# A change to a kernel

A Trainium2 kernel in Tile. Each change is traced through the code before it is run; then its result is given, and at the end why.

## The inputs

From the reference program:

~~~python
D_MODEL = 1024
BATCH = 1
SEQ = 1024
DEPTH = 2
N_MIXERS = 2
HEAD_DIM = 64
N_Q_HEADS = D_MODEL // HEAD_DIM
N_KV_HEADS = N_Q_HEADS // 4
GROUP = N_Q_HEADS // N_KV_HEADS
Q_DIM = N_Q_HEADS * HEAD_DIM
KV_DIM = N_KV_HEADS * HEAD_DIM
QKV_DIM = Q_DIM + 2 * KV_DIM
WINDOW = 128
BLOCK = 128
ROT_DIM = HEAD_DIM // 4
ROPE_THETA = 500000.0
NEG_INF = -1e30
HGRN_DK = 128
HGRN_HEADS = D_MODEL // HGRN_DK
HGRN_DV = D_MODEL // HGRN_HEADS
CHUNK = 64
D_FF = 4 * D_MODEL
NORM_EPS = 1e-5
N_ATTN_LAYERS = (DEPTH + N_MIXERS - 1) // N_MIXERS
N_HGRN_LAYERS = DEPTH // N_MIXERS
kernel_name = "hybrid_swa_sink_hgrn2_sqrelu"
_drawn_inputs = setup_inputs
def setup_inputs(seed: int = 0) -> dict:
    key = jax.random.key(seed)
    ks = jax.random.split(key, 16)
    f32 = jnp.float32
    def nrm(k, shape, scale):
        return jax.random.normal(k, shape, f32) * scale
    x = jax.random.normal(ks[0], (BATCH, SEQ, D_MODEL), f32)
    positions = jnp.broadcast_to(jnp.arange(SEQ, dtype=jnp.int32)[None, :], (BATCH, SEQ))
    return {
        "x": x,
        "positions": positions,
        "mix_norm": 1.0 + nrm(ks[1], (DEPTH, D_MODEL), 0.02),
        "mlp_norm": 1.0 + nrm(ks[2], (DEPTH, D_MODEL), 0.02),
        "final_norm": 1.0 + nrm(ks[3], (D_MODEL,), 0.02),
        "attn_w_qkv": nrm(ks[4], (N_ATTN_LAYERS, D_MODEL, QKV_DIM), D_MODEL ** -0.5),
        "attn_b_qkv": nrm(ks[5], (N_ATTN_LAYERS, QKV_DIM), 0.02),
        "attn_sinks": nrm(ks[6], (N_ATTN_LAYERS, N_Q_HEADS), 0.5),
        "attn_w_o": nrm(ks[7], (N_ATTN_LAYERS, Q_DIM, D_MODEL), Q_DIM ** -0.5),
        "hgrn_w_in": nrm(ks[8], (N_HGRN_LAYERS, D_MODEL, 4 * D_MODEL), D_MODEL ** -0.5),
        "hgrn_g_norm": 1.0 + nrm(ks[9], (N_HGRN_LAYERS, HGRN_HEADS * HGRN_DV), 0.02),
        "hgrn_w_o": nrm(ks[10], (N_HGRN_LAYERS, HGRN_HEADS * HGRN_DV, D_MODEL), D_MODEL ** -0.5),
        "hgrn_lower_bounds": nrm(ks[11], (DEPTH, HGRN_HEADS * HGRN_DK), 0.1),
        "mlp_w_up": nrm(ks[12], (DEPTH, D_MODEL, D_FF), D_MODEL ** -0.5),
        "mlp_w_down": nrm(ks[13], (DEPTH, D_FF, D_MODEL), D_FF ** -0.5),
    }
def setup_inputs(seed=0):
    import zlib
    import numpy as np
    out = dict(_drawn_inputs(seed))
    spreads = {}
    factors = {'mix_norm': 4.24,
     'final_norm': 8.943,
     'attn_sinks': 37.87,
     'hgrn_g_norm': 22.663,
     'hgrn_lower_bounds': 8.0,
     'mlp_norm': 5.717}
    for name, (base, spread) in spreads.items():
        noise = np.random.default_rng([zlib.crc32(name.encode()), seed]).standard_normal(out[name].shape)
        drawn = base * np.exp(spread * noise) if base else spread * noise
        out[name] = __import__('jax').numpy.asarray(drawn.astype(out[name].dtype))
    for name, factor in factors.items():
        out[name] = (out[name] * factor).astype(out[name].dtype)
    return out
~~~

## The kernel

This version passes the check below. Parts that the changes do not touch are left out, as marked.

~~~python
import heapq
from contextlib import ExitStack
import numpy as np
import concourse.bass as bass
import concourse.tile as tile
from concourse import mybir
from concourse.masks import make_identity
F32 = mybir.dt.float32
F32R = mybir.dt.float32r
I32 = mybir.dt.int32
AF = mybir.ActivationFunctionType
ALU = mybir.AluOpType
AX = mybir.AxisListType
P = 128
T = 1024
D = 1024
KT = D // P
NH = 2
TH = T // NH
FF = 4096
MT = FF // P
EPS = 1e-5
N_PAR = 8 * KT
NHQ = 16
NG = 4
HD = 64
ROT = 16
NBLK = T // P
BPH = NBLK // NH
NEG = -1e30
INV_FREQ = [float(v) for v in np.float32(500000.0) ** (-np.arange(0, ROT, 2, dtype=np.float32) / np.float32(ROT))]
MAGIC = 12582912.0
TWO_PI = (6.28125, 2029.0 / 2**20, 2 * np.pi - 6.28125 - 2029.0 / 2**20)
PI_DOWN = float(np.float32(3.1415925))
BUFS = {"a": 57, "t": 9, "m": 5, "x": 2, "s": 4, "sm": 8, "wr": 2, "wh": 5, "wl": 5, "p": 3, "q": 5}
CH = 64
LEVELS = 6
K_SPANS = ((-1, 3), (2, 6), (5, 8))
class View:
    def __init__(self, buf, steps=(), part=None):
        self.buf, self.steps, self.part = buf, steps, part
    def _then(self, *step):
        return View(self.buf, self.steps + (step,), self.part)
    def only(self, *parts):
        return View(self.buf, self.steps, parts)
    def __getitem__(self, key):
        return self._then("__getitem__", (key,), {})
    def bitcast(self, dt):
        return self._then("bitcast", (dt,), {})
    def unsqueeze(self, axis):
        return self._then("unsqueeze", (axis,), {})
    def to_broadcast(self, shape):
        return self._then("to_broadcast", (shape,), {})
    def rearrange(self, pattern, **kw):
        return self._then("rearrange", (pattern,), kw)
    def place(self):
        ap = self.buf.handle()
        for name, args, kw in self.steps:
            ap = getattr(ap, name)(*args, **kw)
        return ap
class Buf:
    def __init__(self, pool, bufs, shape, dtype, tag, name):
        self.pool, self.bufs, self.shape, self.dtype, self.tag, self.name = pool, bufs, shape, dtype, tag, name
        self.tile = None
        self.writer, self.readers = {}, {}
        self.uses = 0
        self.freed = 0.0
    def keys(self, part):
        return set(self.writer) | set(self.readers) if part is None else {*part, None}
    def conflicts(self, part, writes):
        for k in self.keys(part):
            if k in self.writer:
                yield self.writer[k]
            if writes:
                yield from self.readers.get(k, ())
    def note(self, op, part, writes):
        if not writes:
            for k in part or (None,):
                self.readers.setdefault(k, []).append(op)
        elif part is None:
            self.writer, self.readers = {None: op}, {}
        else:
            for k in part:
                self.writer[k], self.readers[k] = op, []
    def handle(self):
        if self.tile is None:
            self.tile = self.pool.tile(self.shape, self.dtype, tag=self.tag, name=self.name, bufs=self.bufs)
        return self.tile
def place(v):
    return v.place() if isinstance(v, View) else v
class Op:
    __slots__ = ("ways", "tail", "bufs", "first", "wait", "ready", "after", "rank", "engine")
LATENCY = 180.0
WEIGH = 1.0
LEAD = 100
EVACUATE = 100
PLAIN = 2
HK = KT // 2
class Schedule:
    def __init__(self):
        self.ops, self.tags, self.lead = [], {}, 0
    def tile(self, pool, bufs, shape, dtype, tag, name):
        return View(Buf(pool, bufs, shape, dtype, tag, name))
    def add(self, ways, outs, ins, tail=0.0):
        op = Op()
        op.ways, op.tail, op.engine = ways, tail, None
        lead = self.lead
        if any(isinstance(v, View) and v.buf.tag == "p" for v in ins):
            lead = max(lead, EVACUATE)
        op.rank, op.ready, op.after, op.first = (len(self.ops) - lead, len(self.ops)), 0.0, [], []
        before, op.bufs = set(), set()
        for views, writes in ((ins, False), (outs, True)):
            for v in views:
                if isinstance(v, View):
                    op.bufs.add(v.buf)
                    before.update(v.buf.conflicts(v.part, writes))
        for views, writes in ((ins, False), (outs, True)):
            for v in views:
                if isinstance(v, View):
                    v.buf.note(op, v.part, writes)
        before.discard(op)
        for b in op.bufs:
            if b.uses == 0:
                op.first.append(b)
                self.tags.setdefault((id(b.pool), b.tag), []).append(b)
            b.uses += 1
        op.wait = len(before) + len(op.first)
        for o in before:
            o.after.append(op)
        for b in op.first:
            b.opener = op
        self.ops.append(op)
    def order(self):
        free_at, pending, ready, done = {}, {}, {}, []
        slots, queue = {}, {}
        for key, bufs in self.tags.items():
            slots[key] = [0.0] * bufs[0].bufs
            queue[key] = list(reversed(bufs))
        def met(op, t):
            op.ready = max(op.ready, t)
            op.wait -= 1
            if op.wait == 0:
                for e in op.ways:
                    heapq.heappush(pending.setdefault(e, []), (op.ready, op.rank, op))
        def give(key):
            while queue[key] and slots[key]:
                met(queue[key].pop().opener, heapq.heappop(slots[key]))
        for op in self.ops:
            if op.wait == 0:
                for e in op.ways:
                    heapq.heappush(pending.setdefault(e, []), (0.0, op.rank, op))
        for key in self.tags:
            give(key)
        def better_elsewhere(op, e, t):
            waiting = sum(o.ways[e][1] for _, o in ready[e] if not o.engine and len(o.ways) == 1)
            for other, (_, cost) in op.ways.items():
                if other != e:
                    ahead = sum(o.ways[other][1] for r, o in ready.get(other, ()) if r < op.rank and not o.engine)
                    if max(t, free_at.get(other, 0.0)) + ahead + cost < t + op.ways[e][1] + WEIGH * waiting:
                        return True
            return False
        while True:
            best = None
            for e in set(pending) | set(ready):
                p, r = pending.setdefault(e, []), ready.setdefault(e, [])
                t = free_at.get(e, 0.0)
                while p and p[0][2].engine:
                    heapq.heappop(p)
                while r and r[0][1].engine:
                    heapq.heappop(r)
                if not r:
                    if not p:
                        continue
                    t = max(t, p[0][0])
# ... lines 175 to 194 left out
            if op is None:
                free_at[e] = t + 50.0
                continue
            op.engine, cost = e, op.ways[e][1]
            free_at[e] = t + cost
            end = t + cost + op.tail
            done.append(op)
            for o in op.after:
                met(o, end + (LATENCY if e not in o.ways else 0.0))
            for b in op.bufs:
                b.uses -= 1
                b.freed = max(b.freed, end)
                if b.uses == 0:
                    key = (id(b.pool), b.tag)
                    heapq.heappush(slots[key], b.freed + LATENCY)
                    give(key)
        assert len(done) == len(self.ops)
        return done
    def issue(self):
        for op in self.order():
            op.ways[op.engine][0]()
class Net:
    def __init__(self, ctx, tc, io):
        self.nc, self.io = tc.nc, io
        self.s = Schedule()
        self.n = 0
        self.x = None
        self.pool = ctx.enter_context(tc.tile_pool(name="sb", bufs=1))
        self.pp = ctx.enter_context(tc.tile_pool(name="ps", bufs=1, space=bass.MemoryType.PSUM))
        self.dram = ctx.enter_context(tc.tile_pool(name="dr", bufs=1, space=bass.MemoryType.DRAM))
        nc = self.nc
        self.par = self.const((P, N_PAR))
        self.dma(self.par, io["par"], 4 * P * N_PAR)
        self.ones = self.const((P, P))
        self.memset(self.ones, 1.0)
        self.mean = self.const((P, 1))
        self.memset(self.mean, 1.0 / D)
        self.eps = self.const((P, 1))
        self.memset(self.eps, EPS)
        zero = self.const((P, P))
        self.memset(zero, 0.0)
        self.ident = self.const((P, P))
        self.op("Pool", nc.gpsimd.affine_select, [self.ident], [zero], 300,
                self.ident, zero, [[-1, P]], ALU.not_equal, 1.0, base=0, channel_multiplier=1)
    def tile(self, tag, bufs, shape, dt, pool=None):
        self.n += 1
        return self.s.tile(pool or self.pool, bufs, list(shape), dt, tag, f"{tag}{self.n}")
    def const(self, shape, dt=F32):
        return self.tile(f"c{self.n}", 1, shape, dt)
    def a(self, dt=F32, shape=(P, TH)):
        return self.tile("a", BUFS["a"], shape, dt)
    def t(self, dt=F32, shape=(P, TH), tag="t"):
        return self.tile(tag, BUFS[tag], shape, dt)
    def psum(self, tag="p"):
        return self.tile(tag, BUFS[tag], (P, TH), F32, self.pp)
    def op(self, engine, fn, outs, ins, cost, *args, tail=0.0, **kw):
        self.s.add({engine: self.call(fn, *args, **kw) + (cost,)}, outs, ins, tail)
    def call(self, fn, *args, **kw):
        def issue():
            fn(*[place(a) for a in args], **{k: place(v) for k, v in kw.items()})
        return (issue,)
    def dma(self, out, in_, nbytes):
        self.op("SP", self.nc.sync.dma_start, [out], [in_], max(650.0, nbytes / 360.0), out, in_, tail=2000.0)
    def memset(self, out, value, e="DVE"):
        self.op(e, self.engine(e).memset, [out], [], 300, out, value)
    def engine(self, e):
        return self.nc.gpsimd if e == "Pool" else self.nc.vector
    def act(self, out, in_, func, n=TH, bias=None, scale=1.0, accum=None):
        kw, cost = {}, 110 + n * 0.83
        if bias is not None:
            kw["bias"] = bias
            cost += 95
        if not isinstance(scale, float):
            cost += 95
        if accum is not None:
            kw["accum_out"] = accum
            cost += 95
        self.op("ACT", self.nc.scalar.activation, [out] + [accum] * (accum is not None), [in_, bias, scale], cost,
                out, in_, func, scale=scale, **kw)
    def copy(self, out, in_, n=TH, engines=("ACT",), psum=True):
        ways = {"ACT": self.call(self.nc.scalar.copy, out, in_) + (110 + n * 0.83,)}
        ways["DVE"] = self.call(self.nc.vector.tensor_copy, out, in_) + (70 + n * (1.04 if psum else 0.52),)
        self.s.add({e: ways[e] for e in engines}, [out], [in_])
    def tt(self, e, out, x, y, alu, n=TH):
        cost = {"DVE": 70 + n * 1.04, "Pool": 190 + n * 1.9}
        engines = ("DVE", "Pool") if e == "any" else (e,)
        ways = {e: self.call(self.engine(e).tensor_tensor, out, x, y, alu) + (cost[e],) for e in engines}
        self.s.add(ways, [out], [x, y])
    def stt(self, out, x, scalar, y, op0, op1, n=TH):
        self.op("DVE", self.nc.vector.scalar_tensor_tensor, [out], [x, scalar, y], 70 + n * 1.04,
                out, x, scalar, y, op0, op1)
    def ts(self, e, out, x, s1, s2, op0, op1=None, n=TH, psum=False):
        cost = 70 + n * (1.04 if psum else 0.52) if e == "DVE" else 190 + n * 0.8
        rest = () if op1 is None else (op1,)
        self.op(e, self.engine(e).tensor_scalar, [out], [x, s1, s2], cost, out, x, s1, s2, op0, *rest)
    def mm(self, out, lhsT, rhs, start, stop, n=TH, rate=1.0, **kw):
        self.op("PE", self.nc.tensor.matmul, [out], [lhsT, rhs], n * rate / 2.4, out, lhsT, rhs, start=start, stop=stop, **kw)
    def mm3(self, out, w, x, start, stop, n=TH, **kw):
        (wh, wl), (xh, xl) = w, x
        self.mm(out, wh, xh, start, False, n, **kw)
        self.mm(out, wh, xl, False, False, n, **kw)
        self.mm(out, wl, xh, False, stop, n, **kw)
    def transpose(self, out, in_):
        self.op("PE", self.nc.tensor.transpose, [out], [in_, self.ident], 60, out, in_, self.ident)
    def gain(self, which, kt):
        return self.par[:, which * KT + kt : which * KT + kt + 1]
    def weight(self, src, lo="any"):
        self.s.lead = LEAD
        raw = self.tile("wr", BUFS["wr"], (P, 1024), F32)
        self.dma(raw, src, 4 * P * 1024)
        hi = self.tile("wh", BUFS["wh"], (P, 1024), F32R)
        wl = self.tile("wl", BUFS["wl"], (P, 1024), F32R)
        self.copy(hi, raw, 1024, ("ACT", "DVE"), False)
        self.tt(lo, wl, raw, hi.bitcast(F32), ALU.subtract, 1024)
        self.s.lead = 0
        return hi, wl
    def split(self, src):
        hi, lo = self.a(F32R), self.a(F32R)
        self.copy(hi, src, TH, ("ACT", "DVE"), False)
        self.tt("any", lo, src, hi.bitcast(F32), ALU.subtract)
        return hi, lo
    def load_x(self, halves=range(NH)):
        self.x = self.x or [[None] * NH for _ in range(KT)]
        for hf in halves:
            for kt in range(KT):
                self.x[kt][hf] = self.a()
                self.dma(self.x[kt][hf], self.io["x"][hf, kt], 4 * P * TH)
    def sum_squares(self, tiles, n=TH):
        acc = None
        for x in tiles:
            sq = self.t()[:, :n]
            self.act(sq, x, AF.Square, n)
            if acc is not None:
                self.tt("any", acc, acc, sq, ALU.add, n)
            acc = sq if acc is None else acc
        return acc
    def token_rstd(self, acc, inner=1.0, outer=1.0, n=TH):
        ps = self.psum("q")
        nb = n // P
        for j in range(nb):
            self.mm(ps[:, j : j + 1], acc[:, j * P : j * P + P], self.mean, True, True, 64, 1)
        v, y, z = (self.t(F32, (P, BPH), "sm")[:, :nb] for _ in range(3))
        self.ts("DVE", v, ps[:, :nb], inner, EPS, ALU.mult, ALU.add, 4)
        self.act(y, v, AF.Sqrt, 4)
        self.op("DVE", self.nc.vector.reciprocal, [y], [y], 100, y, y)
        self.tt("DVE", z, y, y, ALU.mult, 4)
        self.tt("DVE", z, z, v, ALU.mult, 4)
# ... lines 342 to 344 left out
    def spread(self, y, n=TH):
        d = self.t()
        for j in range(n // P):
            self.ts("DVE", d[:, j * P : j * P + P].only(j), self.ident, y[:, j : j + 1], None, ALU.mult, None, P)
        r = self.psum("q")[:, :n]
        self.mm(r, self.ones, d[:, :n], True, True, n, 4)
        return r
    def rstd(self, acc, inner=1.0, outer=1.0, n=TH):
        return self.spread(self.token_rstd(acc, inner, outer, n), n)
    def norm(self, which, hf):
# ... lines 355 to 370 left out
    def square_relu(self, m, hf, c, psum):
# ... lines 372 to 377 left out
        self.hid[m, hf] = self.tile(f"d{self.n}", 1, (P, TH), F32, self.dram)
        self.dma(self.hid[m, hf], r, 4 * P * TH)
    def up(self, m, hf, b):
        if m not in self.w_up:
            self.w_up[m] = self.weight(self.io["up"][self.layer, m])
        hi, lo = self.w_up[m]
        ps = self.psum()
# ... lines 385 to 387 left out
        self.square_relu(m, hf, ps, True)
    def mlp_start(self, layer):
        self.layer, self.w_up, self.hid, self.b = layer, {}, {}, {}
        h = self.norm(2 + layer, 0)
        self.spill(0)
        self.b[0, 0], self.b[1, 0] = h[:HK], h[HK:]
    def combine(self):
        b = self.b
        h = self.norm(2 + self.layer, 1)
        self.spill(1)
        b[0, 1], b[1, 1] = h[:HK], h[HK:]
    def combos(self):
        b = self.b
        t = [[] for _ in range(4)]
        for j in range(HK):
            q = {}
            for at in ((0, 1), (0, 0), (1, 1), (1, 0)):
                q[at] = self.t()
                hi, lo = b[at][j]
                self.tt("any", q[at], hi.bitcast(F32), lo.bitcast(F32), ALU.add)
            t1, t2, t3, t4 = (self.t() for _ in range(4))
            self.tt("any", t1, q[0, 1], q[0, 0], ALU.subtract)
            self.tt("any", t2, q[1, 1], t1, ALU.subtract)
            self.tt("any", t3, q[1, 1], q[0, 1], ALU.subtract)
            self.tt("any", t4, q[1, 0], t2, ALU.subtract)
            for k, z in enumerate((t1, t2, t3, t4)):
                t[k].append(self.split(z))
        return t
    def pair(self, m, t):
        raw = [self.tile("wr", BUFS["wr"], (P, 1024), F32) for _ in range(2)]
        self.s.lead = LEAD
        for r, i in zip(raw, (m, m + MT // 2)):
            self.dma(r, self.io["up"][self.layer, i], 4 * P * 1024)
        a = {(i, k): raw[i][:, k * TH : k * TH + TH] for i in range(2) for k in range(2)}
        s1, s2, s3, s4 = (self.t(tag="m")[:, :TH] for _ in range(4))
        self.tt("any", s1, a[1, 0], a[1, 1], ALU.add)
        self.tt("any", s2, s1, a[0, 0], ALU.subtract)
        self.tt("any", s3, a[0, 0], a[1, 0], ALU.subtract)
        self.tt("any", s4, a[0, 1], s2, ALU.subtract)
        w = []
        for x, y in ((a[0, 0], s1), (a[0, 1], s2), (s4, s3), (a[1, 1], None)):
            hi, lo = (self.tile(tag, BUFS[tag], (P, 1024), F32R) for tag in ("wh", "wl"))
            for k, z in enumerate((x, y)):
                if z is not None:
                    c = slice(k * TH, k * TH + TH)
                    h, l = hi[:, c].only(k), lo[:, c].only(k)
                    self.copy(h, z, TH, ("ACT", "DVE"), False)
                    self.tt("any", l, z, h.bitcast(F32), ALU.subtract)
                    w.append((h, l))
        self.s.lead = 0
        a11, ws1, a12, ws2, ws4, ws3, a22 = w
        b = self.b
        def product(ps, w, x, start, stop):
            for j in range(HK):
                c = slice(j * P, j * P + P)
                more = {} if start else {"skip_group_check": True}
                self.mm3(ps, (w[0][:, c], w[1][:, c]), x[j], start and j == 0, stop and j == HK - 1, **more)
        def read(ps):
            z = self.t()
            self.copy(z, ps)
            return z
        main, side, own = self.psum("q"), self.psum("q"), self.psum()
        product(main, a11, b[0, 0], True, True)
        u1 = read(main)
        product(side, ws1, t[0], True, True)
        p5 = read(side)
        product(own, a12, b[1, 0], True, True)
        product(main, ws2, t[1], False, True)
        u2 = read(main)
        product(side, ws4, b[1, 1], False, True)
        product(main, ws3, t[2], False, True)
        u3 = read(main)
        product(main, a22, t[3], False, True)
        self.tt("DVE", u1, own, u1, ALU.add)
        self.square_relu(m, 0, u1, False)
        self.tt("DVE", u2, side, u2, ALU.add)
        self.square_relu(m, 1, u2, False)
        self.tt("any", p5, p5, u3, ALU.add)
        self.square_relu(m + MT // 2, 1, p5, False)
        self.square_relu(m + MT // 2, 0, main, True)
    def mlp(self, cuts):
        plain = [m + i for m in range(PLAIN) for i in (0, MT // 2)]
        for hf in range(NH):
            for m in plain:
                self.up(m, hf, self.b)
            if not hf:
                self.combine()
        t = self.combos()
        for m in range(PLAIN, MT // 2):
            self.pair(m, t)
        NB = MT // 4
        for blk in range(NB):
            ks = [2 * blk + i + j for i in range(2) for j in (0, MT // 2)]
            h = {}
            for hf in range(NH):
                for k in ks:
                    z = self.t()
                    self.dma(z, self.hid[k, hf], 4 * P * TH)
                    h[k, hf] = self.split(z)
            if blk < NB - 1:
                for mp in range(KT // 2):
                    w = self.weight(self.io["down"][self.layer, blk, mp])
                    for hf in range(NH):
                        for i in range(2):
                            self.down(2 * mp + i, hf, w, i, [h[k, hf] for k in ks], slice(0, TH), blk == 0)
                continue
            ws = [self.weight(self.io["down"][self.layer, blk, mp]) for mp in range(KT // 2)]
            for hf in range(NH):
                for tokens in cuts[hf]:
                    for m in range(KT):
                        self.down(m, hf, ws[m // 2], m % 2, [h[k, hf] for k in ks], tokens, False)
                    yield hf, tokens
    def down(self, m, hf, w, i, h, tokens, first):
        n = tokens.stop - tokens.start
        ps = self.psum()[:, :n]
        for k, (xh, xl) in enumerate(h):
            c = slice((4 * i + k) * P, (4 * i + k + 1) * P)
            self.mm3(ps, (w[0][:, c], w[1][:, c]), (xh[:, tokens], xl[:, tokens]), k == 0, k == len(h) - 1, n)
        x = self.x[m][hf]
        if first:
            x = self.t(tag="x")
            self.dma(x, self.x[m][hf], 4 * P * TH)
            self.x[m][hf] = self.a()
        self.tt("DVE", self.x[m][hf][:, tokens].only(tokens.start), ps, x[:, tokens].only(tokens.start), ALU.add, n)
    def rope_tables(self):
        shape = (P, NBLK, ROT // 2)
        pos = self.const((P, NBLK), I32)
        self.dma(pos, self.io["pos"], 4 * P * NBLK)
        posf = self.const((P, NBLK))
        self.op("DVE", self.nc.vector.tensor_copy, [posf], [pos], 100, posf, pos)
        ang = self.const(shape)
        for j, f in enumerate(INV_FREQ):
            self.ts("DVE", ang[:, :, j], posf, f, None, ALU.mult, None, NBLK)
        self.trig = []
        for shift in (0.25, 0.0):
            turns, r = self.const(shape), self.const(shape)
            n = NBLK * ROT // 2
            self.ts("DVE", turns, ang, float(0.5 / np.pi), shift, ALU.mult, ALU.add, n)
            self.ts("DVE", turns, turns, MAGIC, MAGIC, ALU.add, ALU.subtract, n)
            self.stt(r, turns, -TWO_PI[0], ang, ALU.mult, ALU.add, n)
            self.stt(r, turns, -TWO_PI[1], r, ALU.mult, ALU.add, n)
            self.stt(r, turns, -TWO_PI[2], r, ALU.mult, ALU.add, n)
            if shift:
                self.ts("DVE", r, r, float(np.pi / 2), None, ALU.add, None, n)
            self.ts("DVE", r, r, PI_DOWN, -PI_DOWN, ALU.min, ALU.max, n)
            self.act(r, r, AF.Sin, n)
            self.trig.append(r)
# ... lines 535 to 564 left out
    def k_tiles(self, i):
# ... lines 566 to 571 left out
        return self.ks[i], self.kl[i]
    def rows(self, g):
        lo, hi = slice(0, HD), slice(HD, P)
        return (hi, lo) if g % 2 else (lo, hi)
# ... lines 576 to 594 left out
    def keys_values(self, n, ps, r):
        W = NG * HD
# ... lines 597 to 606 left out
        for i, (first, end) in enumerate(K_SPANS):
# ... lines 608 to 639 left out
    def attend_block(self, g, n, stacks, out):
# ... lines 641 to 643 left out
        r, _ = self.rows(g)
        ks, kl = self.ks[i][g].only(n - 1, n), self.kl[i][g // 2].only(n - 1, n)
# ... lines 646 to 659 left out
        self.op("DVE", self.nc.vector.tensor_reduce, [mx], [m], 610, mx, m[:, :, : P + 1], AX.X, ALU.max, negate=True)
# ... lines 661 to 666 left out
        for j in range(4):
            self.transpose(pt[:, j], m[:, j, :P])
        parts = []
        for mask, first in ((self.own_t, 0), (self.prev_t, 1)):
            if n - first < 0:
                continue
            y = self.t(F32, (P, 4, P))
            self.tt("DVE", y, pt, mask.unsqueeze(1).to_broadcast([P, 4, P]), ALU.mult)
            parts.append((y, self.v[(n - first) // 2].only(n - first)[:, (n - first) % 2, g * HD : g * HD + HD]))
        po = self.psum("q")[:, : 2 * P].rearrange("p (h s) -> p h s", h=2)
        for rr in range(2):
            for k, (y, v) in enumerate(parts):
                self.mm(po[rr * HD : rr * HD + HD], v, y[:, 2 * rr : 2 * rr + 2], k == 0, k == len(parts) - 1, 2 * P, 4)
        for j in range(2):
            self.copy(out[g, j][:, tok].only(n), po[:, j], P)
    def o_proj(self, hf, out):
        a = [self.split(out[g, j]) for g in range(NG) for j in range(2)]
        for m in range(KT):
            hi, lo = self.weight(self.io["wo"][m])
            x = self.t(tag="x")
            self.dma(x, self.io["x"][hf, m], 4 * P * TH)
            ps = self.psum()
            for kt in range(KT):
                c = slice(kt * P, kt * P + P)
                self.mm3(ps, (hi[:, c], lo[:, c]), a[kt], kt == 0, kt == KT - 1)
            self.x[m][hf] = self.a()
            self.tt("DVE", self.x[m][hf], ps, x, ALU.add)
            yield
    def attention(self, layer):
        self.v, self.ks, self.kl = [], [None] * 3, [None] * 3
        self.q = [[None] * 2 for _ in range(NBLK)]
# ... lines 698 to 733 left out
        for lg in range(LEVELS):
# ... lines 735 to 777 left out
    def recurrence(self, hf, e, gates, v, y, total):
        nc = self.nc
        q0, f, k, g = gates
# ... lines 781 to 784 left out
        chunk = lambda z, j: z[:, j * CH : j * CH + CH]
        tot, at = f, 0
        for lg in range(-1, LEVELS):
            H = 1 << max(lg, 0)
            if lg % 2:
                pair = self.psum("q").rearrange("p (l c t) -> p l c t", l=2, c=BPH)
            part = pair[:, (lg + 1) % 2]
            for c in range(BPH):
                for b in range(2):
                    rows = slice(b * CH, b * CH + CH)
                    j = 2 * c + b
                    self.mm(part[rows, c], chunk(k, j), chunk(q if lg >= 0 else q0, j), True, True, CH, 2.4)
            if lg < 0:
                mask = self.diag.unsqueeze(1).to_broadcast([P, BPH, CH])
                self.tt("DVE", scores, part, mask, ALU.mult, 4 * CH)
                continue
            mask = self.level_mask[lg].unsqueeze(1).to_broadcast([P, BPH, CH])
            self.op("DVE", nc.vector.copy_predicated, [scores], [mask, part], 70 + 4 * CH * 1.04, scores, mask, part)
            tot, at = self.double(H, q, k, tot, tots, at)
        cross = self.psum("q")[:CH, : 4 * CH].rearrange("p (c t) -> p c t", c=BPH)
        for c in range(BPH):
            self.mm(cross[:, c], chunk(k, 2 * c), chunk(q, 2 * c + 1), True, True, CH, 2.4)
# ... lines 807 to 811 left out
        tot, at = self.double(CH, q, k, tot, tots, at)
# ... lines 813 to 823 left out
        before = [self.state[e] if hf else None]
# ... lines 825 to 845 left out
        y.append(self.split(g))
    def double(self, H, q, k, tot, tots, at):
        n = TH // (2 * H)
        qv, kv = (z.rearrange("p (n a h) -> p n a h", a=2, h=H) for z in (q, k))
        tv = tot.rearrange("p (n a) -> p n a", a=2)
        first, second = (tv[:, :, a : a + 1].to_broadcast([P, n, H]) for a in range(2))
# ... lines 852 to 871 left out
    def spill(self, hf):
        for kt in range(KT):
            x, self.x[kt][hf] = self.x[kt][hf], self.tile(f"d{self.n}", 1, (P, TH), F32, self.dram)
            self.dma(self.x[kt][hf], x, 4 * P * TH)
    def hgrn(self, layer, h0):
        self.hgrn_constants()
        h = [h0, None]
        self.spill(0)
        ys = []
        for hf in range(NH):
# ... lines 882 to 891 left out
        self.hgrn_out(1, *ys[1])
    def final(self, hf, tokens=slice(0, TH)):
        n = tokens.stop - tokens.start
        xs = [self.x[kt][hf][:, tokens].only(tokens.start) for kt in range(KT)]
        r = self.rstd(self.sum_squares(xs, n), n=n)
        for kt in range(KT):
            y = self.t()[:, :n]
            self.stt(y, xs[kt], self.gain(4, kt), r, ALU.mult, ALU.mult, n)
            self.dma(self.io["out"][hf, kt, :, tokens], y, 4 * P * n)
def run(pieces):
    for _ in pieces:
        pass
def interleave(main, other, n_main, n_other):
    done = 0
    for k, _ in enumerate(main):
        while done * n_main < (k + 1) * n_other and next(other, run) is not run:
            done += 1
    run(other)
def layout(i):
    f = np.ascontiguousarray
    col = lambda v: v.reshape(-1, P).T
    par = np.concatenate(
        [col(i["mix_norm"]), col(i["mlp_norm"]), col(i["final_norm"]), col(i["hgrn_g_norm"])], axis=1
    )
    win = i["hgrn_w_in"][0].reshape(D, 4, D)
    lb = i["hgrn_lower_bounds"]
    bq, wq = i["attn_b_qkv"][0], i["attn_w_qkv"][0]
    heads = np.arange(D).reshape(2, 2, 4, HD).transpose(0, 2, 1, 3).ravel()
    cols = np.concatenate([np.arange(D, D + 2 * NG * HD), heads])
    rows = [
        (4 * g + 2 * r + j) * HD + d for g in range(NG) for j in range(2) for r in range(2) for d in range(HD)
    ]
    wo = i["attn_w_o"][0][np.array(rows)]
    return {
        "x": f(i["x"][0].reshape(NH, TH, KT, P).transpose(0, 2, 3, 1)),
        "par": f(np.concatenate([par, col(lb)], axis=1)),
        "pos": f(i["positions"][0].reshape(NBLK, P).T),
        "sinks": f(i["attn_sinks"][0]),
        "bqkv": f(bq[cols].reshape(3, TH)),
        "wqkv": f(wq[:, cols].reshape(4, 2, P, 3, TH).transpose(3, 0, 2, 1, 4).reshape(3, 4, P, 2 * TH)),
        "wo": f(wo.reshape(KT, P, KT, P).transpose(2, 1, 0, 3).reshape(KT, P, KT * P)),
        "win": f(win[:, [0, 1, 3]].reshape(KT, P, 3, KT, P).transpose(2, 3, 1, 0, 4).reshape(3, KT, P, D)),
        "wi": f(win[:, 2].reshape(4, 2, P, 2, TH).transpose(3, 0, 2, 1, 4).reshape(2, 4, P, 2 * TH)),
        "wg": f(i["hgrn_w_o"][0].reshape(KT, P, KT, P).transpose(2, 1, 0, 3).reshape(KT, P, D)),
        "up": f(i["mlp_w_up"].reshape(2, KT, P, MT, P).transpose(0, 3, 2, 1, 4).reshape(2, MT, P, KT * P)),
        "down": f(
            i["mlp_w_down"].reshape(2, 2, MT // 4, 2, P, KT // 2, 2, P)
            .transpose(0, 2, 5, 4, 6, 3, 1, 7)
            .reshape(2, MT // 4, KT // 2, P, 8 * P)
        ),
    }
def build(arrays, phases):
    import concourse.bacc as bacc
    nc = bacc.Bacc("TRN2", target_bir_lowering=False, num_devices=1)
    io = {
        k: nc.dram_tensor(f"in_{k}", a.shape, mybir.dt.from_np(a.dtype), kind="ExternalInput").ap()
        for k, a in arrays.items()
    }
    io["out"] = nc.dram_tensor("out", (NH, KT, P, TH), F32, kind="ExternalOutput").ap()
    with tile.TileContext(nc) as tc, ExitStack() as ctx:
        net = Net(ctx, tc, io)
        phases(net)
        net.s.issue()
    return nc
def network(net):
    whole, cut = [slice(0, TH)], [slice(0, TH // 2), slice(TH // 2, TH)]
    h = None
    net.attention(0)
    for hf, _ in net.mlp([whole, whole]):
        h = h or net.norm(1, 0)
    net.hgrn(1, h)
    for hf, tokens in net.mlp([whole, cut]):
        net.final(hf, tokens)
def kernel(**inputs):
    from concourse.bass_utils import run_bass_kernel_spmd
    arrays = layout({k: np.asarray(v) for k, v in inputs.items()})
    nc = build(arrays, network)
    r = run_bass_kernel_spmd(nc, [{f"in_{k}": a for k, a in arrays.items()}], core_ids=[0])
    out = r.results[0]["out"]
    return np.ascontiguousarray(out.transpose(0, 3, 1, 2)).reshape(1, T, D)
~~~

## The check

Each version is built for the chip and then run in the instruction-level simulator with its race detector on. The run must end, and the outputs must be finite and agree with the reference within bounds. A version can fail by a data race, a semaphore race, a deadlock, NaN or inf, wrong values, a read of memory that it has not written, or a refusal by the build. The simulator fills memory that was never written with NaN and refuses most reads of bytes that still belong to an earlier tile. Tile gives a tile its slot at its first write; tiles of one tag take their slots in the order in which the code first writes them, while other ready work may be reordered; a deadlock over slots is found when the kernel is built.

## Change 1, to the kernel above

~~~diff
--- before.py
+++ after.py
@@ -63,7 +63,7 @@
         self.pool, self.bufs, self.shape, self.dtype, self.tag, self.name = pool, bufs, shape, dtype, tag, name
         self.tile = None
         self.writer, self.readers = {}, {}
-        self.uses = 0
+        self.uses, self.users = 0, []
         self.freed = 0.0
     def keys(self, part):
         return set(self.writer) | set(self.readers) if part is None else {*part, None}
@@ -84,13 +84,21 @@
                 self.writer[k], self.readers[k] = op, []
     def handle(self):
         if self.tile is None:
-            self.tile = self.pool.tile(self.shape, self.dtype, tag=self.tag, name=self.name, bufs=self.bufs)
+            tag = f"{self.tag}_{self.slot}"
+            self.tile = self.pool.tile(self.shape, self.dtype, tag=tag, name=self.name, bufs=1)
         return self.tile
 def place(v):
     return v.place() if isinstance(v, View) else v
 class Op:
     __slots__ = ("ways", "tail", "bufs", "first", "wait", "ready", "after", "rank", "engine")
-LATENCY = 180.0
+ENGINES = ("SP", "PE", "ACT", "DVE", "Pool")
+LATENCY = {
+    "SP": dict.fromkeys(ENGINES, 100.0),
+    "PE": {"SP": 200.0, "PE": 0.0, "ACT": 197.0, "DVE": 196.0, "Pool": 250.0},
+    "ACT": {"SP": 200.0, "PE": 260.0, "ACT": 0.0, "DVE": 141.0, "Pool": 165.0},
+    "DVE": {"SP": 200.0, "PE": 250.0, "ACT": 128.0, "DVE": 127.0, "Pool": 203.0},
+    "Pool": {"SP": 200.0, "PE": 190.0, "ACT": 75.0, "DVE": 74.0, "Pool": 102.0},
+}
 WEIGH = 1.0
 LEAD = 100
 EVACUATE = 100
@@ -108,33 +116,33 @@
         if any(isinstance(v, View) and v.buf.tag == "p" for v in ins):
             lead = max(lead, EVACUATE)
         op.rank, op.ready, op.after, op.first = (len(self.ops) - lead, len(self.ops)), 0.0, [], []
-        before, op.bufs = set(), set()
+        before, bufs = set(), {}
         for views, writes in ((ins, False), (outs, True)):
             for v in views:
                 if isinstance(v, View):
-                    op.bufs.add(v.buf)
+                    bufs[v.buf] = None
                     before.update(v.buf.conflicts(v.part, writes))
         for views, writes in ((ins, False), (outs, True)):
             for v in views:
                 if isinstance(v, View):
                     v.buf.note(op, v.part, writes)
         before.discard(op)
+        op.bufs = list(bufs)
         for b in op.bufs:
             if b.uses == 0:
                 op.first.append(b)
                 self.tags.setdefault((id(b.pool), b.tag), []).append(b)
             b.uses += 1
-        op.wait = len(before) + len(op.first)
+            b.users.append(op)
+        op.wait = len(before) + len(op.bufs)
         for o in before:
             o.after.append(op)
-        for b in op.first:
-            b.opener = op
         self.ops.append(op)
     def order(self):
         free_at, pending, ready, done = {}, {}, {}, []
         slots, queue = {}, {}
         for key, bufs in self.tags.items():
-            slots[key] = [0.0] * bufs[0].bufs
+            slots[key] = [(0.0, k) for k in range(bufs[0].bufs)]
             queue[key] = list(reversed(bufs))
         def met(op, t):
             op.ready = max(op.ready, t)
@@ -144,7 +152,10 @@
                     heapq.heappush(pending.setdefault(e, []), (op.ready, op.rank, op))
         def give(key):
             while queue[key] and slots[key]:
-                met(queue[key].pop().opener, heapq.heappop(slots[key]))
+                b = queue[key].pop()
+                t, b.slot = heapq.heappop(slots[key])
+                for op in b.users:
+                    met(op, t)
         for op in self.ops:
             if op.wait == 0:
                 for e in op.ways:
@@ -161,7 +172,7 @@
             return False
         while True:
             best = None
-            for e in set(pending) | set(ready):
+            for e in ENGINES:
                 p, r = pending.setdefault(e, []), ready.setdefault(e, [])
                 t = free_at.get(e, 0.0)
                 while p and p[0][2].engine:
@@ -200,13 +211,13 @@
             end = t + cost + op.tail
             done.append(op)
             for o in op.after:
-                met(o, end + (LATENCY if e not in o.ways else 0.0))
+                met(o, end + max(LATENCY[e][w] for w in o.ways))
             for b in op.bufs:
                 b.uses -= 1
                 b.freed = max(b.freed, end)
                 if b.uses == 0:
                     key = (id(b.pool), b.tag)
-                    heapq.heappush(slots[key], b.freed + LATENCY)
+                    heapq.heappush(slots[key], (b.freed + 200.0, b.slot))
                     give(key)
         assert len(done) == len(self.ops)
         return done
@@ -260,7 +271,7 @@
     def engine(self, e):
         return self.nc.gpsimd if e == "Pool" else self.nc.vector
     def act(self, out, in_, func, n=TH, bias=None, scale=1.0, accum=None):
-        kw, cost = {}, 110 + n * 0.83
+        kw, cost = {}, (52 if in_.buf.tag in "pq" else 94) + n * 0.834
         if bias is not None:
             kw["bias"] = bias
             cost += 95
@@ -272,30 +283,31 @@
         self.op("ACT", self.nc.scalar.activation, [out] + [accum] * (accum is not None), [in_, bias, scale], cost,
                 out, in_, func, scale=scale, **kw)
     def copy(self, out, in_, n=TH, engines=("ACT",), psum=True):
-        ways = {"ACT": self.call(self.nc.scalar.copy, out, in_) + (110 + n * 0.83,)}
+        ways = {"ACT": self.call(self.nc.scalar.copy, out, in_) + ((52 if psum else 94) + n * 0.834,)}
         ways["DVE"] = self.call(self.nc.vector.tensor_copy, out, in_) + (70 + n * (1.04 if psum else 0.52),)
         self.s.add({e: ways[e] for e in engines}, [out], [in_])
     def tt(self, e, out, x, y, alu, n=TH):
-        cost = {"DVE": 70 + n * 1.04, "Pool": 190 + n * 1.9}
+        cost = {"DVE": 70 + n * 1.04, "Pool": 147 + n * 2.105}
         engines = ("DVE", "Pool") if e == "any" else (e,)
         ways = {e: self.call(self.engine(e).tensor_tensor, out, x, y, alu) + (cost[e],) for e in engines}
         self.s.add(ways, [out], [x, y])
     def stt(self, out, x, scalar, y, op0, op1, n=TH):
-        self.op("DVE", self.nc.vector.scalar_tensor_tensor, [out], [x, scalar, y], 70 + n * 1.04,
+        self.op("DVE", self.nc.vector.scalar_tensor_tensor, [out], [x, scalar, y], 70 + n * 1.04 + 60 * isinstance(scalar, View),
                 out, x, scalar, y, op0, op1)
     def ts(self, e, out, x, s1, s2, op0, op1=None, n=TH, psum=False):
-        cost = 70 + n * (1.04 if psum else 0.52) if e == "DVE" else 190 + n * 0.8
+        cost = 68 + n * (1.04 if psum else 0.52) if e == "DVE" else 176 + n * 3.33
+        cost += 60 * (isinstance(s1, View) and e == "DVE")
         rest = () if op1 is None else (op1,)
         self.op(e, self.engine(e).tensor_scalar, [out], [x, s1, s2], cost, out, x, s1, s2, op0, *rest)
     def mm(self, out, lhsT, rhs, start, stop, n=TH, rate=1.0, **kw):
-        self.op("PE", self.nc.tensor.matmul, [out], [lhsT, rhs], n * rate / 2.4, out, lhsT, rhs, start=start, stop=stop, **kw)
+        self.op("PE", self.nc.tensor.matmul, [out], [lhsT, rhs], n * rate / 2.4 + 3, out, lhsT, rhs, start=start, stop=stop, **kw)
     def mm3(self, out, w, x, start, stop, n=TH, **kw):
         (wh, wl), (xh, xl) = w, x
         self.mm(out, wh, xh, start, False, n, **kw)
         self.mm(out, wh, xl, False, False, n, **kw)
         self.mm(out, wl, xh, False, stop, n, **kw)
     def transpose(self, out, in_):
-        self.op("PE", self.nc.tensor.transpose, [out], [in_, self.ident], 60, out, in_, self.ident)
+        self.op("PE", self.nc.tensor.transpose, [out], [in_, self.ident], 109, out, in_, self.ident)
     def gain(self, which, kt):
         return self.par[:, which * KT + kt : which * KT + kt + 1]
     def weight(self, src, lo="any"):
@@ -332,7 +344,7 @@
         ps = self.psum("q")
         nb = n // P
         for j in range(nb):
-            self.mm(ps[:, j : j + 1], acc[:, j * P : j * P + P], self.mean, True, True, 64, 1)
+            self.mm(ps[:, j : j + 1], acc[:, j * P : j * P + P], self.mean, True, True, 64, 4)
         v, y, z = (self.t(F32, (P, BPH), "sm")[:, :nb] for _ in range(3))
         self.ts("DVE", v, ps[:, :nb], inner, EPS, ALU.mult, ALU.add, 4)
         self.act(y, v, AF.Sqrt, 4)
@@ -475,40 +487,116 @@
         t = self.combos()
         for m in range(PLAIN, MT // 2):
             self.pair(m, t)
-        NB = MT // 4
-        for blk in range(NB):
-            ks = [2 * blk + i + j for i in range(2) for j in (0, MT // 2)]
-            h = {}
-            for hf in range(NH):
-                for k in ks:
+        last = MT // 2 - 2
+        stagger(self.down_pairs(last), 3)
+        h = {}
+        for hf in range(NH):
+            for p in (last, last + 1):
+                for k in range(2):
                     z = self.t()
-                    self.dma(z, self.hid[k, hf], 4 * P * TH)
-                    h[k, hf] = self.split(z)
-            if blk < NB - 1:
-                for mp in range(KT // 2):
-                    w = self.weight(self.io["down"][self.layer, blk, mp])
-                    for hf in range(NH):
-                        for i in range(2):
-                            self.down(2 * mp + i, hf, w, i, [h[k, hf] for k in ks], slice(0, TH), blk == 0)
-                continue
-            ws = [self.weight(self.io["down"][self.layer, blk, mp]) for mp in range(KT // 2)]
-            for hf in range(NH):
-                for tokens in cuts[hf]:
-                    for m in range(KT):
-                        self.down(m, hf, ws[m // 2], m % 2, [h[k, hf] for k in ks], tokens, False)
-                    yield hf, tokens
-    def down(self, m, hf, w, i, h, tokens, first):
+                    self.dma(z, self.hid[p + k * MT // 2, hf], 4 * P * TH)
+                    h[k, hf, p - last] = self.split(z)
+        ws = [self.weight(self.io["down"][self.layer, mp, :, last * TH :]) for mp in range(HK)]
+        for hf in range(NH):
+            for tokens in cuts[hf]:
+                for m in range(KT):
+                    self.down(m, hf, ws[m % HK], m // HK, h, tokens)
+                yield hf, tokens
+    def down_pairs(self, n):
+        x = {}
+        for p in range(n):
+            x[p] = self.quarters(p)
+            for m in range(HK):
+                if (m < HK // 2) == p % 2:
+                    yield self.down_pair(m, x, range(max(p - 1, 0), p + 1), p < 2)
+        for m in range(HK // 2, HK):
+            yield self.down_pair(m, x, range(n - 1, n), False)
+    def quarters(self, p):
+        q = {}
+        for at in ((0, 0), (0, 1), (1, 1), (1, 0)):
+            q[at] = self.t()
+            self.dma(q[at], self.hid[p + at[0] * MT // 2, at[1]], 4 * P * TH)
+        t1, t2, t3, t4 = (self.t() for _ in range(4))
+        x = {1: self.split(q[0, 0])}
+        self.tt("any", t1, q[0, 1], q[0, 0], ALU.subtract)
+        x[5] = self.split(t1)
+        x[2] = self.split(q[1, 0])
+        self.tt("any", t2, q[1, 1], t1, ALU.subtract)
+        x[6] = self.split(t2)
+        self.tt("any", t3, q[1, 1], q[0, 1], ALU.subtract)
+        x[7] = self.split(t3)
+        x[3] = self.split(q[1, 1])
+        self.tt("any", t4, q[1, 0], t2, ALU.subtract)
+        x[4] = self.split(t4)
+        return x
+    def down_pair(self, m, x, ps, first):
+        n = len(ps)
+        Q = n * P
+        self.s.lead = LEAD
+        raw = self.tile("wr", BUFS["wr"], (P, 1024), F32)[:, : 4 * Q]
+        self.dma(raw, self.io["down"][self.layer, m, :, ps[0] * TH : ps[-1] * TH + TH], 16 * P * Q)
+        raw = raw.rearrange("r (p a c) -> r p a c", a=4, c=P)
+        a11, a12, a22, a21 = (raw[:, :, k] for k in range(4))
+        sa, sb = (self.t(tag="m")[:, : 2 * Q].rearrange("r (s p c) -> r s p c", s=2, c=P) for _ in range(2))
+        s1, s2, s3, s4 = (z[:, k].only(k) for z in (sa, sb) for k in range(2))
+        self.tt("any", s1, a21, a22, ALU.add, Q)
+        self.tt("any", s2, s1, a11, ALU.subtract, Q)
+        self.tt("any", s3, a11, a21, ALU.subtract, Q)
+        self.tt("any", s4, a12, s2, ALU.subtract, Q)
+        w = {}
+        for names in ((1, 2, 4), (5, 6, 7, 3)):
+            hi, lo = (self.tile(tag, BUFS[tag], (P, 1024), F32R) for tag in ("wh", "wl"))
+            if len(names) == 3:
+                parts = [(raw[:, :, :3], *(z[:, : 3 * Q].rearrange("r (p a c) -> r p a c", a=3, c=P) for z in (hi, lo)))]
+                for a, name in enumerate(names):
+                    w[name] = [[z[:, (3 * p + a) * P : (3 * p + a + 1) * P].only(0) for z in (hi, lo)] for p in range(n)]
+            else:
+                parts = [(z, *(y[:, 2 * Q * k : 2 * Q * k + 2 * Q].rearrange("r (s p c) -> r s p c", s=2, c=P) for y in (hi, lo)))
+                         for k, z in enumerate((sa, sb))]
+                for a, name in enumerate(names):
+                    w[name] = [[z[:, (n * a + p) * P : (n * a + p + 1) * P].only(a // 2) for z in (hi, lo)] for p in range(n)]
+            for k, (z, h, l) in enumerate(parts):
+                size = (3 if len(names) == 3 else 2) * Q
+                self.copy(h.only(k), z, size, ("ACT", "DVE"), False)
+                self.tt("any", l.only(k), z, h.only(k).bitcast(F32), ALU.subtract, size)
+        self.s.lead = 0
+        if first:
+            for i in (m, m + HK):
+                for hf in range(NH):
+                    z, self.x[i][hf] = self.x[i][hf], self.a()
+                    self.dma(self.x[i][hf], z, 4 * P * TH)
+        def product(out, name, start, *to):
+            more = {} if start else {"skip_group_check": True}
+            for k, p in enumerate(ps):
+                self.mm3(out, w[name][k], x[p][name], start and k == 0, k == n - 1, **more)
+            self.s.lead = EVACUATE
+            for i, hf in to:
+                y = self.x[m + i * HK][hf]
+                self.tt("DVE", y, out, y, ALU.add)
+            self.s.lead = 0
+        main, side, own = self.psum("q"), self.psum("q"), self.psum()
+        for bank, name, start, to in (
+            (main, 1, True, [(0, 0)]),
+            (side, 5, True, [(1, 1)]),
+            (main, 6, False, [(0, 1)]),
+            (own, 2, True, [(0, 0)]),
+            (main, 7, False, [(1, 1)]),
+            (side, 3, False, [(0, 1)]),
+            (main, 4, False, [(1, 0)]),
+        ):
+            product(bank, name, start, *to)
+            yield
+    def down(self, m, hf, w, i, h, tokens):
         n = tokens.stop - tokens.start
-        ps = self.psum()[:, :n]
-        for k, (xh, xl) in enumerate(h):
-            c = slice((4 * i + k) * P, (4 * i + k + 1) * P)
-            self.mm3(ps, (w[0][:, c], w[1][:, c]), (xh[:, tokens], xl[:, tokens]), k == 0, k == len(h) - 1, n)
-        x = self.x[m][hf]
-        if first:
-            x = self.t(tag="x")
-            self.dma(x, self.x[m][hf], 4 * P * TH)
-            self.x[m][hf] = self.a()
-        self.tt("DVE", self.x[m][hf][:, tokens].only(tokens.start), ps, x[:, tokens].only(tokens.start), ALU.add, n)
+        out = self.psum()[:, :n]
+        quarter = {(0, 0): 0, (0, 1): 1, (1, 1): 2, (1, 0): 3}
+        ks = [(k, p) for p in range(2) for k in range(2)]
+        for k, p in ks:
+            c = slice((4 * p + quarter[i, k]) * P, (4 * p + quarter[i, k] + 1) * P)
+            xh, xl = h[k, hf, p]
+            self.mm3(out, (w[0][:, c], w[1][:, c]), (xh[:, tokens], xl[:, tokens]), (k, p) == ks[0], (k, p) == ks[-1], n)
+        x = self.x[m][hf][:, tokens].only(tokens.start)
+        self.tt("DVE", x, out, x, ALU.add, n)
     def rope_tables(self):
         shape = (P, NBLK, ROT // 2)
         pos = self.const((P, NBLK), I32)
@@ -674,9 +762,9 @@
             self.tt("DVE", y, pt, mask.unsqueeze(1).to_broadcast([P, 4, P]), ALU.mult)
             parts.append((y, self.v[(n - first) // 2].only(n - first)[:, (n - first) % 2, g * HD : g * HD + HD]))
         po = self.psum("q")[:, : 2 * P].rearrange("p (h s) -> p h s", h=2)
-        for rr in range(2):
-            for k, (y, v) in enumerate(parts):
-                self.mm(po[rr * HD : rr * HD + HD], v, y[:, 2 * rr : 2 * rr + 2], k == 0, k == len(parts) - 1, 2 * P, 4)
+        for k, (y, v) in enumerate(parts):
+            for rr in range(2):
+                self.mm(po[rr * HD : rr * HD + HD], v, y[:, 2 * rr : 2 * rr + 2], k == 0, k == len(parts) - 1, 2 * P, 2.5)
         for j in range(2):
             self.copy(out[g, j][:, tok].only(n), po[:, j], P)
     def o_proj(self, hf, out):
@@ -793,7 +881,7 @@
                 for b in range(2):
                     rows = slice(b * CH, b * CH + CH)
                     j = 2 * c + b
-                    self.mm(part[rows, c], chunk(k, j), chunk(q if lg >= 0 else q0, j), True, True, CH, 2.4)
+                    self.mm(part[rows, c], chunk(k, j), chunk(q if lg >= 0 else q0, j), True, True, CH, 2.93)
             if lg < 0:
                 mask = self.diag.unsqueeze(1).to_broadcast([P, BPH, CH])
                 self.tt("DVE", scores, part, mask, ALU.mult, 4 * CH)
@@ -907,6 +995,15 @@
         while done * n_main < (k + 1) * n_other and next(other, run) is not run:
             done += 1
     run(other)
+def stagger(units, n):
+    before = iter(())
+    for unit in units:
+        for _ in range(n):
+            next(before, None)
+            next(unit, None)
+        run(before)
+        before = unit
+    run(before)
 def layout(i):
     f = np.ascontiguousarray
     col = lambda v: v.reshape(-1, P).T
@@ -935,9 +1032,10 @@
         "wg": f(i["hgrn_w_o"][0].reshape(KT, P, KT, P).transpose(2, 1, 0, 3).reshape(KT, P, D)),
         "up": f(i["mlp_w_up"].reshape(2, KT, P, MT, P).transpose(0, 3, 2, 1, 4).reshape(2, MT, P, KT * P)),
         "down": f(
-            i["mlp_w_down"].reshape(2, 2, MT // 4, 2, P, KT // 2, 2, P)
-            .transpose(0, 2, 5, 4, 6, 3, 1, 7)
-            .reshape(2, MT // 4, KT // 2, P, 8 * P)
+            i["mlp_w_down"].reshape(2, 2, MT // 2, P, 2, HK, P)
+            .transpose(0, 5, 3, 2, 4, 1, 6)
+            .reshape(2, HK, P, MT // 2, 4, P)[:, :, :, :, [0, 1, 3, 2]]
+            .reshape(2, HK, P, MT // 2 * TH)
         ),
     }
 def build(arrays, phases):
@@ -951,7 +1049,8 @@
     with tile.TileContext(nc) as tc, ExitStack() as ctx:
         net = Net(ctx, tc, io)
         phases(net)
-        net.s.issue()
+        with tc.manual_schedule():
+            net.s.issue()
     return nc
 def network(net):
     whole, cut = [slice(0, TH)], [slice(0, TH // 2), slice(TH // 2, TH)]
~~~

### Trace

1. Hunks in order.
- `Buf` gains `users`; `handle` makes one Tile tag per slot, `f"{self.tag}_{self.slot}"`, with `bufs=1`.
- `LATENCY` becomes a table; `ENGINES` replaces the set walk.
- `add` makes an op wait on a slot for each of its buffers; `give` hands out `(t, slot)` pairs.
- Costs change in `act`, `copy`, `tt`, `stt`, `ts`, `mm`, `transpose`, `token_rstd`, `attend_block` and `recurrence`.
- `mlp` gets a Winograd down projection: `down_pairs`, `quarters`, `down_pair`, and a new `down`. Tags touched: a, t, m, wr, wh, wl, p, q.
- `attend_block` swaps its matmul loops in one bank.
- `stagger` is new; the `down` layout is new; issue runs inside `tc.manual_schedule()`.

2. Can an op run before its buffer has a slot? `op.wait = len(before) + len(op.bufs)`, and `b.users.append(op)` runs once per op and buffer because `bufs` is a dict. `give` calls `met(op, t)` once per user, so the counts match. `b.slot` exists before any user is issued, and so before `handle`. A slot is pushed back only when `b.uses == 0`, after every user is in `done`. The next tile under that slot tag is therefore issued after all accesses to the old one. Its release depends only on earlier instructions in each queue, so in-order issue cannot form a cycle there.

3. Names: consts become `c3_0`, DRAM tiles `d77_0`, the rest `s_0`, `sm_0`. No two collide within a pool. Slot totals equal the old `bufs`, so space does not grow. PSUM is 3 + 5 = 8 banks as before.

4. `LATENCY[e][w]` covers all five names at both levels. `act` reads `in_.buf.tag`, which needs a View; the visible calls pass Views. Some lines of `order`, `attend_block` and `recurrence` are left out and are not guessed at.

5. Layout. Row = k·2048 + p·128 + r and column = i·512 + m·128 + c. The transpose gives (layer, m, r, p, i, k, c). Slots 2i+k reordered `[0, 1, 3, 2]` are A00, A01, A11, A10, which matches `a11, a12, a22, a21` and `quarter`. The row width is 16·512 = 8192; `last * TH` = 7168 leaves 1024 columns, the shape `weight` expects. The output block is m + 4i, which matches `self.x[m + i * HK]` and, in `down`, `ws[m % HK], m // HK`.

6. Loops of `down_pairs(14)`. p=0: m=2,3 over {0}, first. p=1: m=0,1 over {0,1}, first. p=2: m=2,3 over {1,2}. p=13: m=0,1 over {12,13}. Tail: m=2,3 over {13}. Each m covers 0..13 once. Pairs 14 and 15 go through `down`: `hid[p + k * MT // 2, hf]` names 14, 30, 15, 31. The `hid` keys are 0, 16, 1, 17 from the plain part and m, m+16 for 2..15, so all are written.

7. Is the algebra right? s1=A21+A22, s2=s1−A11, s3=A11−A21, s4=A12−s2; t1=B12−B11, t2=B22−t1, t3=B22−B12, t4=B21−t2. main holds P1, added to C11; then P1+P6, added to C12; then +P7, added to C22; then +A22·t4, added to C21. side holds P5, added to C22; then P5+P3, added to C12. own holds P2, added to C11. Sums: C11=P1+P2, C12=P1+P6+P5+P3, C22=P1+P6+P7+P5, C21=P1+P6+P7+A22·t4. All four are right.

8. Weight offsets, n=2 (Q=256). The first tile holds `(p a c)` with a=3, so block 3p+a, as sliced. In the second, s1,s2 start at 0 and s3,s4 at 2Q, order `(s p c)`: block 2a+p, as sliced by `(n * a + p) * P`. Width 4Q=1024 fits wh and wl; 2Q=512 fits an m tile. For n=1 all halve. Operand shapes agree, [128, n, 3, 128] or [128, 2, n, 128]; three free dims fit a 3-D pattern because the partition count is carried separately.

9. Do the parts hide a dependency? s1..s4 write parts 0 and 1 of `sa`/`sb`; s2 reads s1 under part 0; the copy reads the whole tile with part None, and `keys(None)` takes every key. Copies write `h.only(k)`, and matmuls read `.only(0)` or `.only(a // 2)`, the matching halves. Closed by `keys`.

10. Stagger. Seven yields per unit. U0 steps 1–3, then U0.4, U1.1, U0.5, U1.2, U0.6, U1.3, U0.7. U2 starts only after `run(before)` finishes U0, so in code order at most two units live: q 4 of 5, p 1 of 3, wh and wl 4 of 5, m at most 4 of 5. `raw` dies in its unit's first step, so wr is 1 of 2.

11. Can tag a run out of 57 slots? While `quarters(p)` is added, the previous unit has done names 1, 5, 6. Live: 16 x tiles, 14 of p−1, 8 of p−2 (names 2, 7, 3, 4), 14 new: 52. Had all 14 of p−2 stayed, the count would be 58, one more than the slots, but the three steps done free six tiles. In the tail: 16 + 8 still needed for `h`, plus 16 for `norm(1, 0)`, is 40. Tag t: four q and four sums, 8 of 9. Slots go out in code order and every dependency points backwards, so the earliest unissued op always can proceed.

12. `lead` is zero at each yield, so suspended generators do not leak it; it changes rank only.

13. PSUM bits. main's start clears its own bank only; later products use start False with `skip_group_check` and add onto set bits. `tt` reads `out` before the next matmul writes it, because `conflicts` gives that write the readers. DVE has one PSUM input. No other tile shares the bank.

14. `attend_block`: two groups are now open at once in `po`, rows 0–63 and 64–127. The start for rr=1 clears only quadrants 2 and 3; the Trainium skill (PSUM page) says zero regions are bank × written quadrants, so rr=0's partial survives for k=1. Both use all 128 rows, so there are no different row tiles. A builder check coarser than quadrants is not shown.

15. First reads: `first` loads x into fresh a tiles before the products of that m, from the DRAM tiles of `spill`. m=0,1 load at p=1, before their first product. In-place `tt` adds chain through writer records. Later `down` and `final` use `only(tokens.start)`, and `keys` includes None, so earlier whole writes are seen.

16. Numerics: each product keeps the three-term hi/lo split; a few additions more cost about fp32 rounding.

17. Weighing: no fault found. Riskiest is tag a in the stagger (52 of 57), closed by step 11 and `BUFS["a"]`; next the interleaved groups in `po`, closed by the quadrant rule. What remains is unseen behaviour of the manual schedule. The forecast is that it passes.

Verdict before the run: it passes the check (chance of passing: 80 in 100).

### Result

The version passed the check.

## Why change 1 passed

A near version deadlocked:

~~~text
DeadlockException: Deadlock detected!
Tile wh969_3798 (needed by I-3799, InstTensorCopy from kernel.py::265) is waiting for a slot of tag 'wh_0' of pool 'sb' (bufs=1); all of that tag's slots are held by wh816_3639.
If the tiles on a line above must be live at the same time, raise bufs= for their tag or give some of them another tag.
  line 1066, in kernel: nc = build(arrays, network)
  line 1048, in build: with tile.TileContext(nc) as tc, ExitStack() as ctx:
~~~

From that version to this one (the hunks that bear on the fault; 11 others are left out):

~~~diff
--- before.py
+++ after.py
@@ -64,7 +64,6 @@
         self.tile = None
         self.writer, self.readers = {}, {}
-        self.uses = 0
+        self.uses, self.users = 0, []
         self.freed = 0.0
-        self.last = {}
     def keys(self, part):
         return set(self.writer) | set(self.readers) if part is None else {*part, None}
@@ -127,13 +134,12 @@
                 self.tags.setdefault((id(b.pool), b.tag), []).append(b)
             b.uses += 1
-        op.wait = len(before) + len(op.first)
+            b.users.append(op)
+        op.wait = len(before) + len(op.bufs)
         for o in before:
             o.after.append(op)
-        for b in op.first:
-            b.opener = op
         self.ops.append(op)
     def order(self):
         free_at, pending, ready, done = {}, {}, {}, []
-        slots, queue, last = {}, {}, {}
+        slots, queue = {}, {}
         for key, bufs in self.tags.items():
             slots[key] = [(0.0, k) for k in range(bufs[0].bufs)]
@@ -149,6 +155,6 @@
                 b = queue[key].pop()
                 t, b.slot = heapq.heappop(slots[key])
-                b.before, last[key, b.slot] = last.get((key, b.slot)), b
-                met(b.opener, t)
+                for op in b.users:
+                    met(op, t)
         for op in self.ops:
             if op.wait == 0:
@@ -206,27 +212,21 @@
             done.append(op)
             for o in op.after:
-                met(o, end + (LATENCY if e not in o.ways else 0.0))
+                met(o, end + max(LATENCY[e][w] for w in o.ways))
             for b in op.bufs:
                 b.uses -= 1
-                b.last[e] = op
                 b.freed = max(b.freed, end)
                 if b.uses == 0:
                     key = (id(b.pool), b.tag)
-                    heapq.heappush(slots[key], (b.freed + LATENCY, b.slot))
+                    heapq.heappush(slots[key], (b.freed + 200.0, b.slot))
                     give(key)
         assert len(done) == len(self.ops)
         return done
     def issue(self):
-        after = mybir.DependencyInfo(mybir.DependencyClass.Sync, mybir.DependencyReason.ANTI)
         for op in self.order():
-            op.made = op.ways[op.engine][0]().ins
-            for b in op.first:
-                for o in b.before.last.values() if b.before else ():
-                    self.tc.add_manual_dep(op.made, o.made.name, after)
+            op.ways[op.engine][0]()
 class Net:
     def __init__(self, ctx, tc, io):
         self.nc, self.io = tc.nc, io
         self.s = Schedule()
-        self.s.tc = tc
         self.n = 0
         self.x = None
~~~

The easiest place to break is a tile written in parts. `down_pair` and `pair` fill a `wh` tile by copies marked `h.only(k)` or `.only(k)`. `conflicts` compares a part only with itself and `None`, so the second half's copy does not depend on the first half's.

The near version let only the opener wait: `op.wait = len(before) + len(op.first)` and `met(b.opener, t)`. Its manual dependencies also covered only `op.first`. A copy of the other part could be ordered while the previous tile of that slot still had uses. No missing attribute showed it, because `issue` places tiles only after `order()` has set every `b.slot`. With one Tile tag per slot, `bufs=1` and a manual schedule, that early copy waits for a release standing behind it. The message fits: an `InstTensorCopy` needs `wh969_3798` while `wh816_3639` holds `wh_0`. That it was a second-part copy is likely; the message does not name the part.

This version counts `len(op.bufs)` and runs `for op in b.users: met(op, t)`, so no user precedes the slot. The rule comes from the code and the message. The starting kernel also woke only the opener, but it had a shared tag with five slots and no `tc.manual_schedule()`.

On a chip. No chip run of this version is shown, and a pass in the simulator leaves that open.

The trace in hindsight. The forecast was right. Step 2 decided it: every user of a buffer waits for the slot, and the slot returns only when `uses` reaches 0. Recounted: 16 + 14 + 8 + 14 = 52 for tag a, 58 if all of p−2 stayed; q 4 of 5, p 1 of 3, wh 4 of 5; the products and the block order `[0, 1, 3, 2]` also hold. Step 9 looked at parts only for data dependencies and did not link them to step 2, and step 17 ranked the count of tag a as the riskiest place instead. The pass settles the doubt about the manual schedule and the interleaved groups in `po`, for the simulator only. Steps 11 and 14 touch left-out lines of `norm` and of how `self.v` is filled.

To carry over. When a hand-written scheduler pins tiles to single-slot tags and fixes the issue order, check that every operation touching a tile waits for its slot, not just the first in code order, above all where writes to separate parts carry no dependency on each other.
